# A change to a kernel

A Trainium2 kernel in Tile for eight cores. Each change is traced through the code before it is run; then its result is given, and at the end why.

## The inputs

From the reference program:

~~~python
D_MODEL = 1024
BATCH = 1
SEQ = 256
DEPTH = 2
GRID_W = 64
CTX_LEN = 256
GLA_HEADS = 4
GLA_DK = 32
GLA_DV = 64
GLA_GATE_RANK = 16
GLA_GATE_NORM = 16.0
GLA_CHUNK = 64
GQA_HEADS = 8
GQA_KV_HEADS = 2
GQA_GROUP = GQA_HEADS // GQA_KV_HEADS
GQA_HD = 64
DIFF_HEADS = 4
DIFF_QK = 32
DIFF_V = 64
ROPE_THETA = 10000.0
Q_BLOCK = 128
NORM_EPS = 1e-6
MIX_WIDTH = GLA_HEADS * GLA_DV + GQA_HEADS * GQA_HD + DIFF_HEADS * DIFF_V
IN_WIDTHS = (GLA_HEADS * GLA_DK, GLA_HEADS * GLA_DK, GLA_HEADS * GLA_DV, GLA_HEADS * GLA_DV,
             GLA_GATE_RANK, GLA_GATE_RANK,
             GQA_HEADS * GQA_HD, GQA_KV_HEADS * GQA_HD, GQA_KV_HEADS * GQA_HD,
             DIFF_HEADS * 2 * DIFF_QK, DIFF_HEADS * 2 * DIFF_QK, DIFF_HEADS * DIFF_V)
IN_WIDTH = sum(IN_WIDTHS)
D_FF = 2816
N_EXPERTS = 8
TOP_K = 2
D_FF_EXPERT = 3584
N_DENSE = (DEPTH + 1) // 2
N_MOE = DEPTH // 2
kernel_name = "hybrid_gla_gqa_diffattn_moe_dit_block"
~~~

The reference program's inputs, by name, type and shape, before any split over the cores:

~~~text
x: bfloat16 [1, 256, 1024]
c: bfloat16 [1, 1024]
ctx: bfloat16 [1, 256, 1024]
c_ctx: bfloat16 [1024]
w_mod: bfloat16 [2, 1024, 6144]
b_mod: bfloat16 [2, 6144]
norm_mix: bfloat16 [2, 1024]
norm_ffn: bfloat16 [2, 1024]
w_in: bfloat16 [2, 1024, 2336]
w_out: bfloat16 [2, 1024, 1024]
gla_a2_f: bfloat16 [2, 16, 128]
gla_ab_f: bfloat16 [2, 128]
gla_a2_b: bfloat16 [2, 16, 128]
gla_ab_b: bfloat16 [2, 128]
gla_norm: bfloat16 [2, 64]
gqa_q_norm: bfloat16 [2, 64]
gqa_k_norm: bfloat16 [2, 64]
diff_lam_q1: bfloat16 [2, 32]
diff_lam_k1: bfloat16 [2, 32]
diff_lam_q2: bfloat16 [2, 32]
diff_lam_k2: bfloat16 [2, 32]
diff_norm: bfloat16 [2, 64]
ffn_gate: bfloat16 [1, 1024, 2816]
ffn_up: bfloat16 [1, 1024, 2816]
ffn_down: bfloat16 [1, 2816, 1024]
moe_router: bfloat16 [1, 1024, 8]
moe_gate: bfloat16 [1, 8, 1024, 3584]
moe_up: bfloat16 [1, 8, 1024, 3584]
moe_down: bfloat16 [1, 8, 3584, 1024]
norm_f: bfloat16 [1024]
~~~

## The kernel

This version passes the check below. Parts that the changes do not touch are left out, as marked.

~~~python
import math
import numpy as np
import concourse.bass as bass
from concourse import mybir
F32 = mybir.dt.float32
BF = mybir.dt.bfloat16
H16 = mybir.dt.float16
AF = mybir.ActivationFunctionType
OP = mybir.AluOpType
AX = mybir.AxisListType
ET = mybir.EngineType
GRP = [list(range(8))]
ALL = ("core_a", "core_b", "hbm")
EPS = 1e-6
CAP0 = 80
CAP = 96
KB = 1024
def input_shard_spec():
    return {
        "w_mod": (None, ALL, None),
        "ffn_gate": (None, None, ALL),
        "ffn_up": (None, None, ALL),
# ... lines 23 to 58 left out
def kernel(tc, ins, outs):
    nc = tc.nc
    V, S, G, PE, SP = nc.vector, nc.scalar, nc.gpsimd, nc.tensor, nc.sync
    from contextlib import ExitStack
    with ExitStack() as es:
        mem = es.enter_context(tc.sbuf_pool(name="mem", bufs=1))
        pp = es.enter_context(tc.psum_pool(name="pp", bufs=8))
        with tc.manual_schedule(engines={ET.PE, ET.Activation, ET.DVE, ET.SP}):
            _body(tc, nc, V, S, G, PE, SP, ins, outs, mem, pp)
def _body(tc, nc, V, S, G, PE, SP, ins, outs, mem, pp):
    cnt = [0]
    def T(name, shape, dt, off):
        assert off % 32 == 0, (name, off)
        n = 1
        for d in shape[1:]:
            n *= d
        nb = n * mybir.dt.size(dt)
        assert off + nb <= 208 * KB, (name, off, nb)
        return mem.tile(shape, dt, name=name, tag=name, offset=off)
    class Region:
        def __init__(self, lo, hi, *more):
            self.p, self.hi, self.more = lo, hi, list(more)
        def __call__(self, name, shape, dt):
            n = 1
            for d in shape[1:]:
                n *= d
            nb = (n * mybir.dt.size(dt) + 31) // 32 * 32
            while self.p + nb > self.hi and self.more:
                self.p, self.hi = self.more.pop(0)
            t = T(name, shape, dt, self.p)
            self.p += nb
            assert self.p <= self.hi, (name, self.p, self.hi)
            return t
    def ps(dt=F32):
        cnt[0] += 1
        return pp.tile([128, 512 if dt == F32 else 1024], dt, name=f"ps{cnt[0]}", tag="ps")
    def mm(out, lhsT, rhs, start=True, stop=True):
        return PE.matmul(out, lhsT, rhs, start=start, stop=stop)
    def warm(n, a=None, b=None):
        p = ps()
        for _ in range(n):
            mm(p[:], fg[:, 0, 0:128] if a is None else a, fu[:].rearrange("p k n -> p (k n)")[:, 0:512] if b is None else b)
    FR32 = mybir.dt.float32r
    def mmr(out, lhsT, rhs, start=True, stop=True):
        return PE.matmul(out, lhsT.bitcast(FR32), rhs.bitcast(FR32), start=start, stop=stop)
    def act(out, in_, f, **kw):
        return S.activation(out, in_, f, **kw)
    def bc(ap, axis, n):
        ap = ap.unsqueeze(axis)
        sh = list(ap.shape)
        sh[axis] = n
        return ap.broadcast_to(sh)
    def sync_after(dma, ins_):
        tc.add_manual_dep(dma.ins, ins_.ins.name, mybir.DependencyInfo(mybir.DependencyClass.Sync, mybir.DependencyReason.DATA), reason="pace loads")
    def bcast(out_ap, in_ap, pat, kind="rearrange", stream="x", **kw):
        with tc.collective(replica_groups=GRP, shared_outs=[out_ap], sems=1, stream=stream) as cc:
            (r,) = cc.sems
            inc = cc.remote_dma_broadcast_einops(out_ap, in_ap, remote_sem=r, **{kind: pat}, **kw)
            cc.wait_inc(r, inc, acquire=[out_ap])
# ... lines 118 to 122 left out
    MO = 36 * KB
    GS = 24 * KB
    x_d, ctx_d = ins["x"], ins["ctx"]
    def acopy(o, i):
        act(o, i, AF.Copy)
# ... lines 128 to 130 left out
    wm = [zA("wm0a", [128, 2048], BF), zA("wm0b", [128, 4096], BF), T("wm1", [128, 6144], BF, 60 * KB)]
# ... lines 132 to 135 left out
    NW = 544
# ... lines 137 to 140 left out
    HOFF = 108 * KB
    Hs = [T(f"H{l}", [128, 2, 8, 512], H16, HOFF) for l in range(2)]
    WT = [T("WT0", [128, 8, NW], BF, 132 * KB + 512), T("WT1", [128, 8, NW], BF, 124 * KB)]
# ... lines 144 to 165 left out
    triT = tabc[:, 0:128]
# ... lines 167 to 173 left out
    VA = per("VA", [128, 2], F32)
# ... lines 175 to 187 left out
    def vload(t, r0, n, src, c0=0, c1=128):
        SP.dma_start(out=t[r0:r0 + n, c0:c1], in_=src)
# ... lines 190 to 195 left out
    WCOL = [
# ... lines 197 to 201 left out
    def load_wt(l, i0, i1):
        wv = ins["w_in"][l].rearrange("(k p) n -> p k n", p=128)
        for i, (dst, src, n_) in enumerate(WCOL[i0:i1]):
            d = SP.dma_start(out=WT[l][:, :, dst:dst + n_], in_=wv[:, :, bass.ds(src, n_)])
            if i == 0:
                first = d
        return first
    def dup_wt(l):
        for dst in (288, 352):
            (G.tensor_copy if l else acopy)(WT[l][:, :, dst:dst + 32], WT[l][:, :, dst - 32:dst])
# ... lines 212 to 217 left out
    def small_loads():
        vload(vec2, 48, 8, ins["norm_f"][:].rearrange("(k p) -> k p", p=128))
        for r0, nm, c0, c1 in ((68, "gqa_q_norm", 0, 64), (70, "gqa_k_norm", 0, 64), (72, "diff_norm", 64, 128), (76, "gla_norm", 0, 32)):
            vload(vec2, r0, 2, ins[nm][:, :], c0, c1)
        for i, nm in enumerate(("diff_lam_q1", "diff_lam_k1", "diff_lam_q2", "diff_lam_k2")):
            SP.dma_start(out=lamr[0:1, i], in_=ins[nm][:, :].rearrange("l d -> (l d)").unsqueeze(0))
    def load_a2(l):
        a = a2b[l]
        SP.dma_start(out=a[0:16, 64:96], in_=ins["gla_a2_f"][l])
        SP.dma_start(out=a[16:32, 96:128], in_=ins["gla_a2_b"][l])
        SP.dma_start(out=a[32:33, 64:96], in_=ins["gla_ab_f"][l].unsqueeze(0))
        SP.dma_start(out=a[32:33, 96:128], in_=ins["gla_ab_b"][l].unsqueeze(0))
    def load_wo(l):
        return SP.dma_start(out=wo[l][:], in_=ins["w_out"][l].rearrange("(k p) n -> p k n", p=128))
    idb = per("idb", [128, 128], BF)
    idh = per("idh", [128, 128], H16)
    trib = per("trib", [128, 128], BF)
    ones = per("ones", [1, 128], F32)
    c64 = per("c64", [128, 64], F32)
# ... lines 237 to 240 left out
    def rsq(out, in_, r0=0, r1=128):
        act(out, in_, AF.Ln, bias=epst[r0:r1])
        act(out, out, AF.Exp, scale=-0.5)
    VT = per("VT", [128, 78], F32)
    BT = per("BT", [128, 96], F32)
    XB = {}
    MG = [per(f"MG{l}", [128, 48, 2], F32) for l in range(2)]
    Aa, Af = [None, None], [None, None]
    gf64 = per("gf64", [128, 8, 2], F32)
    mgr = Region(102 * KB, 108 * KB)
    def mod_mm(w, pm):
        for j in range(w.shape[1] // 128):
            mm(pm[:, 4 * j:4 * j + 4], w[:, 128 * j:128 * j + 128], cT[:])
        return pm
    def mod_x(l, j0, j1, pm):
        nj = j1 - j0
        mp = per(f"mp{l}{j0}", [128, nj, 2], F32)
        pmv = pm[:, 0:4 * nj].rearrange("p (b f) -> p b f", f=4)
        V.tensor_copy(mp[:], pmv[:, :, 0:2])
        last = V.tensor_tensor(mp[:], mp[:], pmv[:, :, 2:4], OP.add)
        mg = XB["mg", l, j0] = mgr(f"mg{l}{j0}", [128, 8, 2 * nj], F32)
        bcast(mg[:], mp[:].rearrange("p b w -> p (b w)"), "R p f -> S p R f", kind="repeat", stream="m")
        return last
    def mod_r(l, j0, j1):
        d = MG[l][:, j0:j1]
        V.tensor_reduce(d.rearrange("p b w -> p (b w)"), XB["mg", l, j0][:].rearrange("p r f -> p f r"), AX.X, OP.add)
        return V.tensor_tensor(d, d, bc(BT[:, 48 * l + j0:48 * l + j1], 2, 2), OP.add)
    def mod_a(l):
        a1 = per(f"Aa{l}", [128, 8, 2], F32)
        V.tensor_scalar(a1[:], MG[l][:, 8:16], 1.0, None, OP.add)
        V.tensor_tensor(a1[:], a1[:], bc(VT[:, 16 + 8 * l:24 + 8 * l], 2, 2), OP.mult)
        Aa[l] = a1
    def mod_f(l):
        a2 = per(f"Af{l}", [128, 8, 2], F32)
        V.tensor_scalar(a2[:], MG[l][:, 32:40], 1.0, None, OP.add)
        V.tensor_tensor(a2[:], a2[:], bc(VT[:, 32 + 8 * l:40 + 8 * l], 2, 2), OP.mult)
        Af[l] = a2
        if l == 0:
            V.tensor_scalar(gf64[:], MG[0][:, 40:48], 64.0, None, OP.mult)
# ... lines 280 to 284 left out
    XS_, CS_ = slice(0, 256), slice(256, 512)
    pm0 = mod_mm(wm[0], ps())
    mp0_i = mod_x(0, 0, 16, pm0)
    V.tensor_copy(idb[:], ident)
    V.tensor_copy(idh[:], ident)
    for a in a2b:
        G.tensor_copy(a[64:96, 32:64], ident[64:96, 64:96])
    for t_, sl in ((Kt, CS_), (Qt, CS_), (Kx, XS_), (Qx, XS_)):
# ... lines 293 to 305 left out
    PE.transpose(pv_[:, 0:128], vec[:], idb[:])
    warm(14, wm[0][:, 0:128], wm[0][:, 0:512])
    sync_after(load_wt(0, 0, 11), mp0_i)
    SP.dma_start(out=tab[:], in_=tab_d[:, 128:1024])
# ... lines 310 to 312 left out
    small_loads()
    SP.dma_start(out=wm[1][:], in_=ins["w_mod"][0, :, 2048:6144])
    SP.dma_start(out=tabc[:], in_=tab_d[:, 1024:1408])
    SP.dma_start(out=wm[2][:], in_=ins["w_mod"][1])
    load_a2(1)
    SP.dma_start(out=rtb[:], in_=ins["moe_router"][0].rearrange("(k p) e -> p k e", p=128))
# ... lines 319 to 330 left out
    def ssq(g):
        a, b = 2 * g, 2 * g + 1
        act(sqj[0][:], xr[:, a], AF.Square, scale=1.0 / 32, accum_out=ssx[:, a:a + 1])
        V.tensor_tensor_reduce(out=sqj[1][:], in0=xr[:, b], in1=xr[:, b], scale=1.0 / 1024, scalar=0.0, op0=OP.mult, op1=OP.add, accum_out=ssx[:, b:b + 1])
    def ssr(g):
        rsq(ssx[:, 2 * g:2 * g + 2], ssx[:, 2 * g:2 * g + 2])
    def xnorm(g, i):
        for t in (2 * g + i,):
            if t == 1:
                act(xn[t][:], xr[:, t], AF.Copy, scale=ssx[:, t:t + 1])
            else:
                V.tensor_scalar(xn[t][:], xr[:, t], ssx[:, t:t + 1], None, OP.mult)
    pts = {}
    def h0_pe(c2, g):
        pt = pts[c2, g] = ps()
        for ci in range(2):
            c = 2 * c2 + ci
            for t in range(2):
                PE.transpose(pt[:, 256 * ci + 128 * t:256 * ci + 128 * t + 128], xn[2 * g + t][:, 128 * c:128 * c + 128], ident)
    def h0_ev(c2, g):
        H = Hs[0]
        xt = xt_[c2]
        sl = slice(256 * g, 256 * g + 256)
        for ci in range(2):
            c = 2 * c2 + ci
            src = pts[c2, g][:, 256 * ci:256 * ci + 256]
            if g and c2 == 3:
                V.tensor_scalar(xt[:, ci], src, Aa[0][:, c, g:g + 1], MG[0][:, c, g:g + 1], OP.mult, OP.add)
            else:
                act(xt[:, ci], src, AF.Identity, bias=MG[0][:, c, g:g + 1], scale=Aa[0][:, c, g:g + 1])
        G.tensor_copy(H[:, 0, 2 * c2:2 * c2 + 2, sl], xt[:])
    def h0_lo(c2, g):
        H = Hs[0]
        xt = xt_[c2]
        sl = slice(256 * g, 256 * g + 256)
        cc_ = slice(2 * c2, 2 * c2 + 2)
        V.tensor_tensor(H[:, 1, cc_, sl], xt[:], H[:, 0, cc_, sl], OP.subtract)
# ... lines 368 to 373 left out
    xnorm(0, 1)
    mod_r(0, 0, 16)
    mod_a(0)
    for c2 in range(4):
# ... lines 378 to 382 left out
    def late_consts():
        pv2 = ps(BF)
        PE.transpose(pv2[:, 0:128], vec2[:], idb[:])
        V.tensor_copy(VT[:, 48:56], pv2[:, 48:56])
        V.tensor_copy(VT[:, 68:78], pv2[:, 68:78])
        V.memset(wcol[:, 0:2], 32 ** -0.5)
        V.memset(wcol[:, 2:4], 1.0)
        V.tensor_scalar(wcol[0:64, 0:2], VT[0:64, 68:70], 0.125, None, OP.mult)
        V.tensor_copy(wcol[0:64, 2:4], VT[0:64, 70:72])
        for l in range(2):
            V.tensor_scalar(dnw[:, l:l + 1], VT[:, 72 + l:73 + l], 1.0 - lam0[l], None, OP.mult)
    def own_x():
        pxo = ps(BF)
        for c in range(8):
            PE.transpose(pxo[:, 64 * c:64 * c + 64], xo[:, 128 * c:128 * c + 128], idb[0:64, 0:64])
        act(xT[:].rearrange("p c t -> p (c t)"), pxo[:, 0:512], AF.Copy)
    def lam():
        lamp = per("lamp", [1, 2, 64], F32)
        V.tensor_tensor(lamp[:], lamr[:, 0::2], lamr[:, 1::2], OP.mult)
        lams = per("lams", [1, 4], F32)
        V.tensor_reduce(lams[:], lamp[:].rearrange("o i (l d) -> o (i l) d", l=2), AX.X, OP.add)
        lame = per("lame", [1, 4], F32)
        act(lame[:], lams[:], AF.Exp)
        yield
        lamd = per("lamd", [1, 2], F32)
        V.tensor_tensor(lamd[:], lame[:, 2:4], lame[:, 0:2], OP.subtract)
        lamn = per("lamn", [1, 2], F32)
        for l in range(2):
            V.tensor_scalar(lamn[:, l:l + 1], lamd[:, l:l + 1], -lam0[l], None, OP.add)
        plam = ps()
        last = mm(plam[:, 0:2], ones[0:1, :], lamn[:])
        yield last
        V.tensor_copy(nlam[:], plam[:, 0:2])
        V.tensor_copy(trib[:], triT)
    stt_ = per("stt", [128, 12, 4], F32)
    ownR = [Region(26 * KB, 36 * KB), Region(132 * KB + 512, 141 * KB)]
    def mix(l):
        at = Region(AT0, KQ0, (KQ0 + 6 * KB, 208 * KB))
        n = f"_{l}"
        nq = 512 if l == 0 else 256
        nt = nq // 128
        W = WT[l]
        H = Hs[l]
        bP = [at(f"P{l}_{i}", [128, 512], H16) for i in range(4)]
        bT = [at(f"PT{l}_{i}", [128, 512], H16) for i in range(4)]
        bD = [at(f"D{l}_{i}", [128, 128], H16) for i in range(4)]
        sqk = at("sqk" + n, [64, 512], F32)
        sqq = at("sqq" + n, [64, nq], F32)
        K2 = at("K2" + n, [96, 256], F32)
        Q2 = at("Q2" + n, [96, 256], F32)
        va = at("va" + n, [128, 4, 160], H16)
        Lg = at("Lg" + n, [128, 512], F32)
        Ep = at("Ep" + n, [128, 512], F32)
        Em = at("Em" + n, [128, 512], F32)
        sc = at("sc" + n, [128, 512], F32)
        kd = at("kd" + n, [128, 512], F32)
        qd = at("qd" + n, [128, nq], F32)
        kr = at("kr" + n, [128, 4, 64], F32)
        vg = at("vg" + n, [128, 4, 32], F32)
        KV = at("KV" + n, [128, 8, 32], F32)
        dec = at("dec" + n, [128, 8], F32)
        At = at("At" + n, [128, 4, 128], H16)
        A2 = at("A2" + n, [128, 4, 128], H16)
        os_ = at("os" + n, [32, nq], F32)
        ng = nq // 256
        OG = at("OG" + n, [32, 8, 2, ng, 32], F32)
        def ogv(i, g):
            return OG[:, :, i, g]
        def tv(ap):
            return ap.rearrange("p (s t) -> p s t", t=32)
        OAs = [at(f"OA{g}" + n, [128, 256], F32) for g in range(nq // 256)]
        rcol = at("rcol" + n, [128, 4], F32)
        Bk, Bq, B2, B3 = ps(), ps(), ps(), ps()
        ALL_, XS, CS = slice(0, 512), slice(0, 256), slice(256, 512)
        QS = slice(0, nq)
        gp = {}
        def stat(j):
            return stt_[:, (8 if l else 0) + j]
        def projk(c, hl, cols=ALL_):
            i_ = mm(Bk[:, cols], W[:, c, 128:256], H[:, hl, c, cols], c == 0 and hl == 0, c == 7 and hl == 1)
            if cols == CS:
                XB.setdefault(("first", l), i_)
        def projq(c, hl, cols=QS):
            mm(Bq[:, cols], W[:, c, 0:128], H[:, hl, c, cols], c == 0 and hl == 0, c == 7 and hl == 1)
        def proj3(c, cols=ALL_):
            mm(B3[:, cols], W[:, c, 256:384], H[:, 0, c, cols], c == 0, c == 7)
        def vproj(tp):
            pvv = gp["v", tp] = ps()
            for t2 in range(2):
                t = 2 * tp + t2
                for c in range(8):
                    mm(pvv[:, 160 * t2:160 * t2 + 160], H[:, 0, c, 128 * t:128 * t + 128], W[:, c, 384:544], c == 0, c == 7)
        def vevac(tp):
            pvw = gp["v", tp][:, 0:320].rearrange("p (t n) -> p t n", t=2)
            act(va[:, 2 * tp:2 * tp + 2], pvw, AF.Copy)
            act(vg[:, 2 * tp:2 * tp + 2], pvw[:, :, 0:32], AF.Copy)
        def k_sq(sl):
            act(sqk[:, sl], Bk[0:64, sl], AF.Square)
        def k_ss(sl):
            if "pk" not in gp:
                gp["pk"] = ps()
            mmr(gp["pk"][0:64, sl], c64[0:64, 0:64], sqk[:, sl])
        def k_r(sl):
            rsq(Rk[0:64, sl], gp["pk"][0:64, sl], 0, 64)
        def k_t(sl):
            V.scalar_tensor_tensor(Kt[0:96, sl], Bk[0:96, sl], wcol[:, 2 + l:3 + l], Rk[:, sl], OP.mult, OP.mult)
        def k_rope_pe():
            gp["rk"] = ps()
            mm(gp["rk"][0:96, XS], perm[0:96, 0:96], Kt[0:96, XS])
        def k_rope():
            V.tensor_tensor(K2[:], Kt[0:96, XS], cosT[0:96], OP.mult)
            V.tensor_tensor(Kx[0:96], gp["rk"][0:96, XS], sinT[0:96], OP.mult)
            V.tensor_tensor(Kx[0:96], Kx[0:96], K2[:], OP.add)
        def q_t():
            act(Qt[0:96, QS], Bq[0:96, QS], AF.Copy, scale=wcol[:, l:l + 1])
            act(sqq[:, QS], Bq[0:64, QS], AF.Square)
        def q_rope_pe():
            gp["rq"] = ps()
            mm(gp["rq"][0:96, XS], perm[0:96, 0:96], Qt[0:96, XS])
        def q_pr():
            gp["pr"] = ps()
            for t in range(nt):
                mmr(gp["pr"][:, 2 * t:2 * t + 2], sqq[0:64, 128 * t:128 * t + 128], c64[0:64, 0:2])
        def q_rope():
            V.tensor_tensor(Q2[:], Qt[0:96, XS], cosT[0:96], OP.mult)
            V.tensor_tensor(Qx[0:96], gp["rq"][0:96, XS], sinT[0:96], OP.mult)
            V.tensor_tensor(Qx[0:96], Qx[0:96], Q2[:], OP.add)
        def q_r():
            rsq(rcol[:, 0:nt], gp["pr"][:, 0:2 * nt:2])
        def g_p4(sl):
            V.tensor_copy(p4[0:32, sl], Bk[96:128, sl])
            if sl.start < nq:
                V.tensor_copy(p4[64:96, sl], Bq[96:128, sl])
        def g_z(sl):
            mm(B2[:, sl], a2b[l][:], p4[:, sl])
        def g_ls(sl):
            act(Lg[:, sl], B2[:, sl], AF.Abs)
            act(Lg[:, sl], Lg[:, sl], AF.Exp, scale=-1.0)
            act(Lg[:, sl], Lg[:, sl], AF.Ln, bias=1.0)
        def g_mn(sl):
            V.scalar_tensor_tensor(Lg[:, sl], B2[:, sl], 0.0, Lg[:, sl], OP.min, OP.subtract)
        def scan_f(sl):
            V.tensor_tensor_scan(sc[64:96, sl], Em_c[64:96, sl], Lg[64:96, sl], 0.0, OP.mult, OP.add)
        def scan_b(sl):
            rv = slice(sl.stop - 1, sl.start - 1 if sl.start else None, -1)
            V.tensor_tensor_scan(sc[96:128, rv], Em_c[96:128, rv], Lg[96:128, rv], 0.0, OP.mult, OP.add)
        def decays(sl, q):
            act(Em[64:128, sl], sc[64:128, sl], AF.Exp, scale=-1.0 / 16)
            act(Ep[64:128, sl], sc[64:128, sl], AF.Exp, scale=1.0 / 16)
            if q:
                act(Ep[32:64, QS], Lg[32:64, QS], AF.Exp)
        def kdqd(sl, q):
            V.tensor_tensor(kd[64:128, sl], B3[64:128, sl], Em[64:128, sl], OP.mult)
            if q:
                V.scalar_tensor_tensor(qd[64:128, QS], B3[0:64, QS], 32 ** -0.5, Ep[64:128, QS], OP.mult, OP.mult)
            cs = slice(sl.start // 64, sl.stop // 64)
            V.tensor_copy(dec[64:96, cs], Ep[64:96, sl.start + 63:sl.stop:64])
            V.tensor_copy(dec[96:128, cs], Ep[96:128, sl.start:sl.stop:64])
        def kr_pe(sl):
            pkr = gp["kr"] = ps()
            for t in range(sl.start // 128, sl.stop // 128):
                PE.transpose(pkr[:, 64 * t:64 * t + 64], kd[64:128, 128 * t:128 * t + 128], ident[64:128, 64:128])
        def kr_ev(sl):
            t0, t1 = sl.start // 128, sl.stop // 128
            act(kr[:, t0:t1].rearrange("p t d -> p (t d)"), gp["kr"][:, 64 * t0:64 * t1], AF.Copy)
        def a_pe():
            AFp, ABp = gp["A"] = ps(), ps()
            for t in range(nt):
                c_ = slice(128 * t, 128 * t + 128)
                mm(AFp[:, c_], kd[64:96, c_], qd[64:96, c_])
                mm(ABp[:, c_], kd[96:128, c_], qd[96:128, c_])
        def a_ev():
            AFp, ABp = gp["A"]
            V.tensor_tensor(At[:, 0:nt], AFp[:, QS].rearrange("p (t c) -> p t c", t=nt), bc(mfT, 1, nt), OP.mult)
            V.tensor_tensor(A2[:, 0:nt], ABp[:, QS].rearrange("p (t c) -> p t c", t=nt), bc(mbT, 1, nt), OP.mult)
        def kv_pe(sl):
            kvf, kvb = gp["kv"] = ps(), ps()
            for ch in range(sl.start // 64, sl.stop // 64):
                t, hf = ch // 2, 64 * (ch % 2)
                dst = kvf if ch % 2 == 0 else kvb
                mm(dst[64:128, 64 * t:64 * t + 32], kr[hf:hf + 64, t, :], vg[hf:hf + 64, t, :])
        def kv_ev(sl):
            decb = bc(dec[64:128], 2, 32)
            t0, t1 = sl.start // 128, sl.stop // 128
            for i, kvp in enumerate(gp["kv"]):
                c_ = slice(2 * t0 + i, 2 * t1 + i - 1, 2)
                V.tensor_tensor(KV[64:128, c_], kvp[64:128, 64 * t0:64 * t1].rearrange("p (t e) -> p t e", e=64)[:, :, 0:32], decb[:, c_], OP.mult)
        def states():
            fo = [4, 5, 6, 7, 0, 1, 2, 3]
            bo = [7, 6, 5, 4, 3, 2, 1, 0]
            for i in range(7):
                for (E_, lo, hi, od) in ((V, 64, 96, fo), (V, 96, 128, bo)):
                    a, b = od[i], od[i + 1]
                    E_.scalar_tensor_tensor(St[lo:hi, b], St[lo:hi, a], dec[lo:hi, a:a + 1], KV[lo:hi, a], OP.mult, OP.add)
        def rs():
            V.tensor_tensor(Ep[32:64, QS], B2[32:64, QS], Ep[32:64, QS], OP.mult)
        def o_pe1():
            oT = gp["o"] = ps()
            for t in range(nt):
                c_ = slice(128 * t, 128 * t + 128)
                mm(oT[0:32, c_], va[:, t, 0:32], At[:, t, :], t == 0, False)
                mm(oT[0:32, c_], va[:, t, 0:32], A2[:, t, :], False, False)
        def o_pe2():
            for ch in range(nq // 64):
                c2 = slice(64 * ch, 64 * ch + 64)
                mm(gp["o"][0:32, c2], St[64:128, ch, :], qd[64:128, c2], False, ch == nq // 64 - 1)
        def o_ev():
            act(os_[:, QS], gp["o"][0:32, QS], AF.Square)
            for g in range(nq // 256):
                sl = slice(256 * g, 256 * g + 256)
                V.scalar_tensor_tensor(ogv(0, g), tv(gp["o"][0:32, sl]), VT[0:32, 76 + l:77 + l], tv(Ep[32:64, sl]), OP.mult, OP.mult)
        def o_ss():
            pss = ps()
            mmr(pss[0:32, QS], c64[0:32, 0:32], os_[:, QS])
            for g in range(nq // 256):
                act(ogv(1, g), tv(pss[0:32, 256 * g:256 * g + 256]), AF.Copy)
        def send_g():
            RB = ownR[0](f"RB{l}", [32, 8, 2 * ng * 32], F32)
            bcast(RB[:], OG[:].rearrange("p s i g t -> p s (i g t)"), "R p S f -> S p R f", stream="g")
            RBv = RB[:].rearrange("p r (i g t) -> p r i g t", i=2, g=ng)
            for g in range(ng):
                XB["RB", l, g] = RBv[:, :, :, g]
        oap = [None, None]
        sps, ptps = {}, {}
        def jg(j):
            return j // 4, (j // 2) % 2, j % 2
        def nk(j):
            return 256 if j >= 4 else 512
        def score(pr, halves=(0, 1)):
            g, qt, _ = jg(2 * pr)
            if 2 * pr not in sps:
                sps[2 * pr], sps[2 * pr + 1] = ps(), ps()
            s0, s1 = sps[2 * pr], sps[2 * pr + 1]
            if g == 0:
                q_ = slice(128 * qt, 128 * qt + 128)
                for (dst, ksrc, kc) in [((XS, Kx, XS), (CS, Kt, CS))[h_] for h_ in halves]:
                    for sp, r in ((s0, slice(0, 64)), (s1, slice(64, 128))):
                        mm(sp[:, dst], Qx[r, q_], ksrc[r, kc])
            else:
                q_ = slice(256 + 128 * qt, 384 + 128 * qt)
                for sp, r in ((s0, slice(0, 64)), (s1, slice(64, 128))):
                    mm(sp[:, XS], Qt[r, q_], Kt[r, CS])
        def rmax(j):
            g, qt, m = jg(j)
            st = stat(j)
            V.tensor_reduce(st[:, 0:1], sps[j][:, 0:nk(j)], AX.X, OP.max, negate=True)
            if m == 0:
                V.tensor_tensor(st[:, 0:1], st[:, 0:1], rcol[:, 2 * g + qt:2 * g + qt + 1], OP.mult)
        def expo(j):
            g, qt, m = jg(j)
            st = stat(j)
            kw = {"scale": rcol[:, 2 * g + qt:2 * g + qt + 1]} if m == 0 else {}
            act(bP[j % 4][:, 0:nk(j)], sps[j][:, 0:nk(j)], AF.Exp, bias=st[:, 0:1], accum_out=st[:, 2:3], **kw)
        def diag(j):
            st = stat(j)
            V.reciprocal(st[:, 3:4], st[:, 2:3])
            V.tensor_scalar(bD[j % 4][:], idh[:], st[:, 3:4], None, OP.mult)
        def transp(j):
            p = ptps[j] = ps()
            for kt in range(nk(j) // 128):
                mm(p[:, 128 * kt:128 * kt + 128], bP[j % 4][:, 128 * kt:128 * kt + 128], bD[j % 4][:])
        def evac(j):
            act(bT[j % 4][:, 0:nk(j)], ptps[j][:, 0:nk(j)], AF.Copy)
        def pvm(j):
            g, qt, m = jg(j)
            if oap[g] is None:
                oap[g] = ps()
            nkt = nk(j) // 128
            qc = slice(128 * qt, 128 * qt + 128)
            for kt in range(nkt):
                mm(oap[g][64 * m:64 * m + 64, qc], va[:, 2 * g + kt, 32 + 64 * m:96 + 64 * m], bT[j % 4][:, 128 * kt:128 * kt + 128], kt == 0, kt == nkt - 1)
        def send_a(g):
            V.tensor_copy(OAs[g][:], oap[g][:, 0:256])
            RA = XB["RA", l, g] = ownR[g](f"RA{l}{g}", [128, 8, 32], F32)
            bcast(RA[:], OAs[g][:].rearrange("p (s t) -> p s t", s=8), "R p S t -> S p R t", stream="xc"[g])
        if l == 0:
            lg_ = lam()
            def pr_(c2, cols):
                for hl in range(2):
                    for c in (2 * c2, 2 * c2 + 1):
                        projk(c, hl, cols)
                        projq(c, hl, cols)
            h0_ev(0, 0)
            ssr(1)
            xnorm(1, 0)
            h0_lo(0, 0)
            xnorm(1, 1)
            h0_ev(1, 0)
            h0_lo(1, 0)
            pr_(0, XS)
# ... lines 673 to 684 left out
            for c2 in range(4):
                h0_ev(c2, 1)
                h0_lo(c2, 1)
                if c2 == 3:
                    next(lg_)
                pr_(c2, CS)
            next(lg_)
            late_consts()
            k_sq(ALL_)
            act(sqq[:, QS], Bq[0:64, QS], AF.Square)
            g_p4(ALL_)
# ... lines 696 to 700 left out
            for c in range(2, 4):
                proj3(c)
            g_z(ALL_)
            g_ls(ALL_)
            k_t(ALL_)
            for c in range(4, 7):
                proj3(c)
            q_rope_pe()
            q_pr()
            proj3(7)
            k_rope_pe()
            vproj(0)
            q_rope()
            k_rope()
            g_mn(ALL_)
            scan_f(ALL_)
            scan_b(ALL_)
            score(0)
            for _ in lg_:
                pass
            q_r()
            own_x()
            vproj(1)
            vevac(0)
            score(1)
            vevac(1)
            decays(ALL_, False)
            rmax(0)
            expo(0)
            kdqd(ALL_, True)
            kr_pe(ALL_)
            rmax(1)
            kr_ev(ALL_)
            kv_pe(ALL_)
            expo(1)
            act(Ep[32:64, QS], Lg[32:64, QS], AF.Exp)
            rmax(2)
            diag(0)
            rmax(3)
            kv_ev(ALL_)
            a_pe()
            diag(1)
            transp(0)
            states()
            expo(2)
            transp(1)
            evac(0)
            a_ev()
            evac(1)
            expo(3)
            pmb = mod_mm(wm[1], ps())
            pvm(0)
            pvm(1)
            diag(2)
            diag(3)
            rs()
            transp(2)
            transp(3)
            o_pe1()
            o_pe2()
            evac(2)
            evac(3)
            mod_x(0, 16, 48, pmb)
            o_ev()
            o_ss()
            score(2)
            pvm(2)
            pvm(3)
            send_g()
            rmax(4)
            expo(4)
            rmax(5)
            expo(5)
            score(3)
            send_a(0)
            XB["lamd"] = mod_r(0, 16, 48)
            diag(4)
            diag(5)
            rmax(6)
            expo(6)
            transp(4)
            transp(5)
            def ctx_tail():
                rmax(7)
                expo(7)
                evac(4)
                evac(5)
                yield
                diag(6)
                diag(7)
                transp(6)
                transp(7)
                pvm(4)
                pvm(5)
                evac(6)
                evac(7)
                yield
                pvm(6)
                pvm(7)
                send_a(1)
                yield
            return ctx_tail
        else:
            def pk_(sl):
                for c in range(8):
                    for hl in range(2):
                        projk(c, hl, sl)
            def p3_(sl):
                for c in range(8):
                    proj3(c, sl)
            def layer1(fo1):
                def step():
                    next(fo1, None)
                for c in range(8):
                    for hl in range(2):
                        projq(c, hl)
                step()
                moe_load(2, after=XB["pf", 1], part=(0,))
                step()
                q_t()
                pk_(XS)
                q_rope_pe()
                step()
                step()
                q_pr()
                g_p4(XS)
                k_sq(XS)
                g_z(XS)
                p3_(XS)
                k_ss(XS)
                q_rope()
                q_r()
                k_r(XS)
                g_ls(XS)
                vproj(0)
                k_t(XS)
                g_mn(XS)
                k_rope_pe()
                vevac(0)
                k_rope()
                scan_f(XS)
                scan_b(XS)
                pk_(CS)
                g_p4(CS)
                k_sq(CS)
                p3_(CS)
                k_ss(CS)
                k_r(CS)
                decays(XS, True)
                k_t(CS)
                score(0, (0,))
                g_z(CS)
                score(0, (1,))
                g_ls(CS)
                kdqd(XS, True)
                g_mn(CS)
                kr_pe(XS)
                score(1)
                scan_f(CS)
                scan_b(CS)
                kr_ev(XS)
                rmax(0)
                expo(0)
                rmax(1)
                decays(CS, False)
                expo(1)
                kdqd(CS, False)
                vproj(1)
                kr_pe(CS)
                a_pe()
                diag(0)
                diag(1)
                kr_ev(CS)
                vevac(1)
                rmax(2)
                expo(2)
                kv_pe(XS)
                kv_ev(XS)
                rmax(3)
                expo(3)
                kv_pe(CS)
                kv_ev(CS)
                a_ev()
                transp(0)
                transp(1)
                evac(0)
                evac(1)
                o_pe1()
                states()
                diag(2)
                diag(3)
                rs()
                transp(2)
                transp(3)
                evac(2)
                evac(3)
                o_pe2()
                o_ev()
                pvm(0)
                pvm(1)
                o_ss()
                send_g()
                pvm(2)
                pvm(3)
                send_a(0)
                warm(5, wgs[0][:, 0, 0:128], wgs[1][:, 0])
            return layer1
    def rr(*gens):
        gens = [g for g in gens]
        while gens:
            for g in list(gens):
                try:
                    next(g)
                except StopIteration:
                    gens.remove(g)
    X1 = {}
    NV = {}
    def wout(l, g, xin):
        own = ownR[g]
        RA, RB = XB["RA", l, g], XB["RB", l, g]
        n = f"{l}{g}"
        cat = own("cat" + n, [128, 8, 32], H16)
        ssp = own("ssp" + n, [32, 4, 32], F32)
        dd = own("dd" + n, [128, 4, 32], F32)
        dq_ = own("dq" + n, [128, 4, 32], F32)
        XB["dd", l, g] = V.scalar_tensor_tensor(dd[64:128], RA[64:128, 1::2], nlam[64:128, l:l + 1], RA[64:128, 0::2], OP.mult, OP.add)
        act(dq_[64:128], dd[64:128], AF.Square)
        V.tensor_tensor(ssp[:], RB[:, 0::2, 1], RB[:, 1::2, 1], OP.add)
        yield
        pd = ps()
        XB["pd", l] = mmr(pd[64:128, 0:128], c64[64:128, 0:64], dq_[64:128].rearrange("p h t -> p (h t)"))
        V.tensor_copy(cat[0:64, 2:6], RA[0:64, 0::2])
        V.tensor_copy(cat[64:128, 2:6], RA[0:64, 1::2])
        rsq(ssp[:], ssp[:], 0, 32)
        yield
        rsq(dq_[64:128].rearrange("p h t -> p (h t)"), pd[64:128, 0:128], 64, 128)
        for j in range(4):
            V.tensor_tensor(cat[32 * j:32 * j + 32, 0:2], RB[:, j::4, 0], ssp[:, j // 2::2], OP.mult)
        yield
        for j in range(2):
            V.scalar_tensor_tensor(cat[64 * j:64 * j + 64, 6:8], dd[64:128, j::2], dnw[64:128, l:l + 1], dq_[64:128, j::2], OP.mult, OP.mult)
        py = ps()
        ko = [2, 3, 4, 5, 0, 1, 6, 7]
        for kk in ko:
            for c in range(8):
                mm(py[:, 32 * c:32 * c + 32], wo[l][:, kk, 128 * c:128 * c + 128], cat[:, kk], kk == ko[0] and c == 0, kk == ko[-1] and c == 7)
        if l:
            warm(4, wgs[0][:, 0, 0:128], wgs[1][:, 0])
        yield
        X1[l, g] = resid(xin, py, MG[l][:, 16:24, g], f"x{l}1_{g}")
        yield
    def resid(xin, psrc, gate, name, reg=None):
        x1 = x01[int(name[-1])] if name[:3] == "x01" else (reg or per)(name, [128, 8, 32], F32)
        V.tensor_tensor(x1[:], psrc[:, 0:256].rearrange("p (c t) -> p c t", c=8), bc(gate, 2, 32), OP.mult)
        V.tensor_tensor(x1[:], x1[:], xin, OP.add)
        return x1
    def norm_mod(x1, A_, B_, name, reg, out16=None):
        v = reg(name, [128, 8, 32], F32)
# ... lines 959 to 962 left out
        NV[name], NV[name + "u"] = v, u
        yield
        V.tensor_reduce(r1[:], v[:].rearrange("p c t -> p t c"), AX.X, OP.add)
        p = ps()
        mmr(p[:, 0:32], c1k[:], r1[:])
        yield
        rsq(r1[:], p[:, 0:32])
        yield
        if B_ is None:
            V.tensor_tensor(out16 if out16 is not None else v[:], u[:], bc(r1[:], 1, 8), OP.mult)
            return
        w = reg(name + "w", [128, 8, 32], F32) if name == "v2" else u
        V.tensor_tensor(w[:], u[:], bc(r1[:], 1, 8), OP.mult)
# ... lines 976 to 981 left out
    FP = [fb(f"FP{g}", [128, 8, 8, 32], H16) for g in (1, 0)][::-1]
    FR = [(fb, fb1)[g](f"FR{g}", [128, 8, 256], H16) for g in range(2)]
# ... lines 984 to 986 left out
    def ffn_in(g):
        own = ownR[g]
        h2 = own(f"h2{g}", [128, 256], H16)
        yield from norm_mod(X1[0, g], Af[0][:, :, g], MG[0][:, 24:32, g], f"v0{g}", own, h2[:].rearrange("p (c t) -> p c t", c=8))
        bcast(H2[g][:].rearrange("p r c t -> p r (c t)"), h2[:], "R p f -> S p R f", kind="repeat", stream="xc"[g])
    PGS = {}
    def ffn_up_mm(g):
        pgs = {}
        for b in range(3):
            m = 128 if b < 2 else 96
            for nm, w in (("g", fg), ("u", fu)):
                if b != 1:
                    pgs[nm, b] = ps()
                p = pgs[nm, b - b % 2]
                sl = slice(256 * (b % 2), 256 * (b % 2) + 256)
                for c in range(8):
                    i_ = mm(p[0:m, sl], w[:, c, 128 * b:128 * b + m], H2[g][:, :, c, :], c == 0, c == 7)
                    PGS.setdefault(("first", g), i_)
                    if c % 4 == 3:
                        yield
        PGS[g] = pgs
    def ffn_act(g):
        pgs = PGS[g]
        for b, m, k in ((0, 128, 2), (2, 96, 1)):
            act(sg[g][0:m, b:b + k].rearrange("p b t -> p (b t)"), pgs["g", b][0:m, 0:256 * k], AF.Silu)
            XB["am", g] = V.scalar_tensor_tensor(am[g][0:m, b:b + k].rearrange("p b t -> p (b t)"), pgs["u", b][0:m, 0:256 * k], 1.0 / 64, sg[g][0:m, b:b + k].rearrange("p b t -> p (b t)"), OP.mult, OP.mult)
    def ffn_down_(g):
        for c2 in range(4):
# ... lines 1015 to 1023 left out
            else:
                V.tensor_copy(FP[g][:, :, 2 * c2:2 * c2 + 2], src)
            yield
        bcast(FR[g][:], FP[g][:].rearrange("p s c t -> p s (c t)"), "R p S f -> S p R f", stream="xc"[g])
    X2 = {}
    def ffn_out(g):
        pf = ps()
        for k in range(8):
            XB["pf", g] = mm(pf[:, 0:256], idh[:], FR[g][:, k], k == 0, k == 7)
        X2[g] = resid(X1[0, g][:], pf, gf64[:, :, g], f"x2_{g}")
        own = (fb, fb1)[g]
        hp = own(f"hp{g}", [128, 2, 8, 32], H16)
        yield from norm_mod(X2[g], Aa[1][:, :, g], MG[1][:, 0:8, g], f"v1{g}", own)
        v = NV[f"v1{g}"]
        act(hp[:, 0], v[:], AF.Copy)
        V.tensor_tensor(hp[:, 1], v[:], hp[:, 0], OP.subtract)
        H = Hs[1]
        Hv = H[:].rearrange("p h c (g r t) -> p g (h c) r t", g=2, r=8)[:, g]
        hv = hp[:].rearrange("p h c t -> p (h c) t")
        with tc.collective(replica_groups=GRP, shared_outs=[H[:, :, :, 256 * g:256 * g + 256]], sems=1, stream="xc"[g]) as cc:
            (r,) = cc.sems
            inc = 0
            for h in range(2):
                fs = slice(8 * h, 8 * h + 8)
                inc += cc.remote_dma_broadcast_einops(Hv[:, fs], hv[:, fs], remote_sem=r, repeat="R p f t -> S p f R t")
            cc.wait_inc(r, inc, acquire=[H[:, :, :, 256 * g:256 * g + 256]])
    wgs, wus, wds = [], [], []
    for gi in range(7):
        o = MO + gi * GS
        wgs.append(T(f"mg_{gi}", [128, 8, 512], BF, o))
        wus.append(T(f"mu_{gi}", [128, 8, 512], BF, o + 8 * KB))
        wds.append(T(f"md_{gi}", [128, 4, 1024], BF, o + 16 * KB))
    def moe_load(gi, after=None, part=(0, 1, 2)):
        cs = slice(512 * gi, 512 * gi + 512)
        pr = [(wgs[gi], ins["moe_gate"][0, 0][:, cs]), (wus[gi], ins["moe_up"][0, 0][:, cs]), (wds[gi], ins["moe_down"][0, 0][cs, :])]
        for i in part:
            d = SP.dma_start(out=pr[i][0][:], in_=pr[i][1].rearrange("(k p) n -> p k n", p=128))
            if after is not None:
                sync_after(d, after)
                after = None
    def seq(*gs):
        for g in gs:
            yield from g
    ctx_tail = mix(0)()
    moe_load(0, after=XB["lamd"], part=(0,))
    def lag(n):
        for _ in range(n):
            yield
    def late():
        yield
        yield
        mod_f(0)
        yield
        yield
        pm1 = mod_mm(wm[2], ps())
        yield from lag(5)
        mod_x(1, 0, 48, pm1)
    rr(seq(wout(0, 0, xT[:, :, 0:32]), ffn_in(0), lag(4), ffn_up_mm(0)), late(), seq(ctx_tail, lag(6), wout(0, 1, xT[:, :, 32:64]), ffn_in(1)))
    S.preload_act_table_set("silu_and_others")
    ffn_act(0)
    rr(ffn_down_(0))
    mod_r(1, 0, 48)
    mod_a(1)
    mod_f(1)
    rtf = per("rtf", [128, 8, 8], F32)
    V.tensor_copy(rtf[:], rtb[:])
    Bb = per("Bb", [128, 8, 32], F32)
    V.tensor_copy(Bb[:], bc(MG[1][:, 24:32, 0], 2, 32))
    brt = per("brt", [32, 8], F32)
    moe_load(0, after=PGS["first", 0], part=(1, 2))
    moe_load(1, after=XB["am", 0], part=(0,))
    fo0 = ffn_out(0)
    rr(ffn_up_mm(1), seq(lag(9), (next(fo0) for _ in range(1))))
    moe_load(1, after=XB["pf", 0], part=(1, 2))
    next(fo0)
    ffn_act(1)
    S.preload_act_table_set("natural_log_exp_and_others")
    next(fo0)
    rr(ffn_down_(1), fo0)
    pbr = ps()
    for c in range(8):
        mm(pbr[0:32, 0:8], Bb[:, c], rtf[:, c], c == 0, c == 7)
    V.tensor_copy(brt[:], pbr[0:32, 0:8])
    warm(6)
    ownR[0] = Region(26 * KB, 36 * KB)
    mix(1)(ffn_out(1))
    sync_after(load_wo(1), XB[("first", 1)])
    moe_load(2, part=(1, 2))
    moe_load(3, part=(0, 1))
    rr(wout(1, 0, X2[0][:]))
    moe_load(3, after=XB["pd", 1], part=(2,))
    moe_load(4, part=(0,))
    x3 = X1[1, 0]
    mo = Region(180 * KB, 204 * KB)
    h3 = mo("h3", [128, 8, 32], H16)
    HR = mo("HR", [32, 1024], H16)
    CW = mo("CW", [32, 8], F32)
    lg = mo("lg", [32, 8], F32)
    l8 = mo("l8", [32, 8], F32)
    le = mo("le", [32, 8], F32)
    lt = per("lt", [32, 4], F32)
    CE = mo("CE", [128, 2, 8], F32)
    HS = T("HS", [128, 2, 1024], H16, db0)
    def router():
        pl = ps()
        u, v = NV["v2u"], NV["v2"]
        for c in range(8):
            mm(pl[0:32, 8:9], v[:, c], c1k[:, 0:1], c == 0, False)
        for c in range(8):
            mm(pl[0:32, 0:8], u[:, c], rtf[:, c], False, c == 7)
        yield
        rsq(lt[:, 3:4], pl[0:32, 8:9], 0, 32)
        V.scalar_tensor_tensor(lg[:], pl[0:32, 0:8], lt[:, 3:4], brt[:], OP.mult, OP.add)
        yield
        V.max(l8[:], lg[:])
        V.tensor_scalar(lt[:, 0:1], l8[:, 0:1], -1.0, None, OP.mult)
# ... lines 1140 to 1155 left out
    for h in range(2):
        ph = ps(H16)
        phs.append(ph)
        for c in range(4):
            PE.transpose(ph[0:32, 128 * c:128 * c + 128], h3[:, 4 * h + c], idh[:])
    next(ro, None)
    act(HR[:, 0:512], phs[0][0:32, 0:512], AF.Copy)
    V.tensor_copy(HR[:, 512:1024], phs[1][0:32, 0:512])
    bcast(HS[:], HR[:], "R (p a) f -> S (R p) a f", kind="repeat", stream="x", sizes={"a": 2, "p": 16})
    S.preload_act_table_set("silu_and_others")
    warm(5, wgs[0][:, 0, 0:128], wgs[1][:, 0])
    ce = per("ce", [128, 2], F32)
    mk = per("mk", [128, 2], F32)
# ... lines 1169 to 1173 left out
    pq = ps()
    mm(pq[:, 0:1], trib[:], mkb[:, 0:1])
    mm(pq[:, 1:2], trib[:], mkb[:, 1:2], True, False)
    mm(pq[:, 1:2], oneb[:], mkb[:, 0:1], False, True)
    mm(pq[:, 2:3], oneb[:], mkb[:, 0:1], True, False)
    mm(pq[:, 2:3], oneb[:], mkb[:, 1:2], False, True)
    pos = per("pos", [128, 2], F32)
    cnti = per("cnti", [1, 1], mybir.dt.int32)
# ... lines 1182 to 1187 left out
    ST = mr("ST", [CAP, 8, 16, 2], BF)
# ... lines 1189 to 1191 left out
    OT = [fin(f"OT{h}", [128, 4 * CAP], BF) for h in range(2)]
    OR = [fin(f"OR{h}", [CAP, 512], BF) for h in range(2)]
    EP = [T(f"EP{h}", [128, 8, 4, 32], BF, db0 + 4128 + 2048 * h) for h in range(2)]
    ER = [T(f"ER{h}", [128, 8, 128], BF, dx0 + 2048 * h) for h in range(2)]
    def gather(base):
# ... lines 1197 to 1215 left out
        for a in range(2):
            PE.transpose(pst[0:n, 128 * a:128 * a + 128], selc[:, a, 0:n], idh[:])
        V.tensor_copy(ST[0:n].rearrange("k r p a -> k a r p"), pst[0:n, 0:256].rearrange("k (a r p) -> k a r p", a=2, r=8))
        return i_
    def experts(n, first):
        po = [ps(), ps()]
        def down(gi):
            am_ = amm[gi % 2]
            for h in range(2):
                for b in range(4):
                    for c in range(4):
                        mm(po[h][:, n * c:n * c + n], wds[gi][:, b, 512 * h + 128 * c:512 * h + 128 * c + 128], am_[:, n * b:n * b + n], gi == 0 and b == 0 and c == 0, gi == 6 and b == 3 and c == 3)
# ... lines 1228 to 1265 left out
    moe_load(4, after=sel_i, part=(1, 2))
    for gi in range(5, 7):
        moe_load(gi)
    with tc.If(cntv <= CAP0) as few:
        experts(CAP0, True)
    with few.Else():
        experts(CAP, True)
        with tc.If(cntv > CAP):
            for base in (CAP, 2 * CAP):
                gather(base)
                experts(min(CAP, 256 - base), False)
    fin = Region(MO, MO + 40 * KB)
    S.preload_act_table_set("natural_log_exp_and_others")
    warm(8, idb[:], wds[6][:, 0, 0:512])
    pe_ = ps()
    for h in range(2):
# ... lines 1282 to 1292 left out
    for h in range(2):
        cs = slice(512 * h, 512 * h + 512)
        zr = fin(f"zr{h}", [32, 512], BF)
        ZO = fin(f"ZO{h}", [128, 2, 512], BF)
# ... lines 1297 to 1306 left out
~~~

## The check

Each version is built for the chip and then run in the instruction-level simulator with its race detector on. The run must end, and the outputs must be finite and agree with the reference within bounds. A version can fail by a data race, a semaphore race, a deadlock, NaN or inf, wrong values, a read of memory that it has not written, or a refusal by the build. The simulator fills memory that was never written with NaN and refuses most reads of bytes that still belong to an earlier tile. Tile gives a tile its slot at its first write; tiles of one tag take their slots in the order in which the code first writes them, while other ready work may be reordered; a deadlock over slots is found when the kernel is built.

## Change 1, to the kernel above

~~~diff
--- before.py
+++ after.py
@@ -413,7 +413,6 @@
         last = mm(plam[:, 0:2], ones[0:1, :], lamn[:])
         yield last
         V.tensor_copy(nlam[:], plam[:, 0:2])
-        V.tensor_copy(trib[:], triT)
     stt_ = per("stt", [128, 12, 4], F32)
     ownR = [Region(26 * KB, 36 * KB), Region(132 * KB + 512, 141 * KB)]
     def mix(l):
@@ -636,7 +635,7 @@
         def diag(j):
             st = stat(j)
             V.reciprocal(st[:, 3:4], st[:, 2:3])
-            V.tensor_scalar(bD[j % 4][:], idh[:], st[:, 3:4], None, OP.mult)
+            return V.tensor_scalar(bD[j % 4][:], idh[:], st[:, 3:4], None, OP.mult)
         def transp(j):
             p = ptps[j] = ps()
             for kt in range(nk(j) // 128):
@@ -733,48 +732,49 @@
             kr_ev(ALL_)
             kv_pe(ALL_)
             expo(1)
+            a_pe()
             act(Ep[32:64, QS], Lg[32:64, QS], AF.Exp)
             rmax(2)
+            rmax(3)
             diag(0)
-            rmax(3)
+            diag(1)
+            expo(2)
+            expo(3)
+            warm(1, H[:, 0, 0, 0:128], H[:, 0, 1])
+            transp(0)
+            transp(1)
+            a_ev()
             kv_ev(ALL_)
-            a_pe()
-            diag(1)
-            transp(0)
+            evac(0)
+            evac(1)
+            diag(2)
+            diag(3)
+            o_pe1()
             states()
-            expo(2)
-            transp(1)
-            evac(0)
-            a_ev()
-            evac(1)
-            expo(3)
-            pmb = mod_mm(wm[1], ps())
+            transp(2)
+            transp(3)
             pvm(0)
             pvm(1)
-            diag(2)
-            diag(3)
-            rs()
-            transp(2)
-            transp(3)
-            o_pe1()
-            o_pe2()
             evac(2)
             evac(3)
-            mod_x(0, 16, 48, pmb)
-            o_ev()
-            o_ss()
-            score(2)
+            rs()
+            warm(2, H[:, 0, 0, 0:128], H[:, 0, 1])
             pvm(2)
             pvm(3)
+            score(2)
+            o_pe2()
+            o_ev()
+            send_a(0)
+            o_ss()
             send_g()
+            score(3)
+            pmb = mod_mm(wm[1], ps())
+            mod_x(0, 16, 48, pmb)
             rmax(4)
             expo(4)
             rmax(5)
             expo(5)
-            score(3)
-            send_a(0)
-            XB["lamd"] = mod_r(0, 16, 48)
-            diag(4)
+            XB["lamd"] = diag(4)
             diag(5)
             rmax(6)
             expo(6)
@@ -801,105 +801,108 @@
                 yield
             return ctx_tail
         else:
-            def pk_(sl):
+            def pk_(sl, hl):
                 for c in range(8):
-                    for hl in range(2):
-                        projk(c, hl, sl)
+                    projk(c, hl, sl)
+            def pq_(hl):
+                for c in range(8):
+                    projq(c, hl)
             def p3_(sl):
                 for c in range(8):
                     proj3(c, sl)
             def layer1(fo1):
                 def step():
                     next(fo1, None)
-                for c in range(8):
-                    for hl in range(2):
-                        projq(c, hl)
+                pq_(0)
                 step()
                 moe_load(2, after=XB["pf", 1], part=(0,))
+                pq_(1)
                 step()
-                q_t()
-                pk_(XS)
-                q_rope_pe()
+                pk_(XS, 0)
                 step()
                 step()
-                q_pr()
+                pk_(XS, 1)
+                q_t()
                 g_p4(XS)
                 k_sq(XS)
+                p3_(XS)
                 g_z(XS)
-                p3_(XS)
+                q_rope_pe()
                 k_ss(XS)
+                q_pr()
                 q_rope()
-                q_r()
                 k_r(XS)
                 g_ls(XS)
+                q_r()
                 vproj(0)
                 k_t(XS)
                 g_mn(XS)
                 k_rope_pe()
+                scan_f(XS)
+                scan_b(XS)
                 vevac(0)
                 k_rope()
-                scan_f(XS)
-                scan_b(XS)
-                pk_(CS)
+                decays(XS, True)
+                kdqd(XS, True)
+                kr_pe(XS)
+                a_pe()
+                kr_ev(XS)
+                kv_pe(XS)
+                a_ev()
+                kv_ev(XS)
+                pk_(CS, 0)
+                pk_(CS, 1)
+                k_sq(CS)
                 g_p4(CS)
-                k_sq(CS)
                 p3_(CS)
+                g_z(CS)
                 k_ss(CS)
+                score(0, (0,))
+                g_ls(CS)
                 k_r(CS)
-                decays(XS, True)
+                g_mn(CS)
+                scan_f(CS)
                 k_t(CS)
-                score(0, (0,))
-                g_z(CS)
+                scan_b(CS)
                 score(0, (1,))
-                g_ls(CS)
-                kdqd(XS, True)
-                g_mn(CS)
-                kr_pe(XS)
+                vproj(1)
                 score(1)
-                scan_f(CS)
-                scan_b(CS)
-                kr_ev(XS)
                 rmax(0)
-                expo(0)
+                decays(CS, False)
+                kdqd(CS, False)
+                kr_pe(CS)
                 rmax(1)
-                decays(CS, False)
-                expo(1)
-                kdqd(CS, False)
-                vproj(1)
-                kr_pe(CS)
-                a_pe()
-                diag(0)
-                diag(1)
                 kr_ev(CS)
                 vevac(1)
+                kv_pe(CS)
+                expo(0)
+                expo(1)
+                diag(0)
+                kv_ev(CS)
+                diag(1)
+                states()
+                transp(0)
+                transp(1)
+                o_pe1()
                 rmax(2)
+                evac(0)
+                evac(1)
                 expo(2)
-                kv_pe(XS)
-                kv_ev(XS)
+                pvm(0)
+                pvm(1)
+                o_pe2()
+                rs()
+                o_ev()
                 rmax(3)
                 expo(3)
-                kv_pe(CS)
-                kv_ev(CS)
-                a_ev()
-                transp(0)
-                transp(1)
-                evac(0)
-                evac(1)
-                o_pe1()
-                states()
+                o_ss()
+                send_g()
                 diag(2)
                 diag(3)
-                rs()
                 transp(2)
                 transp(3)
                 evac(2)
                 evac(3)
-                o_pe2()
-                o_ev()
-                pvm(0)
-                pvm(1)
-                o_ss()
-                send_g()
                 pvm(2)
                 pvm(3)
                 send_a(0)
@@ -1072,11 +1075,13 @@
     def late():
         yield
         yield
+        yield
+        mod_r(0, 16, 48)
         mod_f(0)
         yield
         yield
         pm1 = mod_mm(wm[2], ps())
-        yield from lag(5)
+        yield from lag(4)
         mod_x(1, 0, 48, pm1)
     rr(seq(wout(0, 0, xT[:, :, 0:32]), ffn_in(0), lag(4), ffn_up_mm(0)), late(), seq(ctx_tail, lag(6), wout(0, 1, xT[:, :, 32:64]), ffn_in(1)))
     S.preload_act_table_set("silu_and_others")
@@ -1087,6 +1092,7 @@
     mod_f(1)
     rtf = per("rtf", [128, 8, 8], F32)
     V.tensor_copy(rtf[:], rtb[:])
+    V.tensor_copy(trib[:], triT)
     Bb = per("Bb", [128, 8, 32], F32)
     V.tensor_copy(Bb[:], bc(MG[1][:, 24:32, 0], 2, 32))
     brt = per("brt", [32, 8], F32)
~~~

### Trace

**Step 1. The hunks.**
- `lam`: the copy `V.tensor_copy(trib[:], triT)` is removed.
- `diag`: it now returns its last instruction.
- Layer 0 of `mix`: `a_pe` moves ahead of `kv_ev`. Two `warm` calls read `H`. `pmb`/`mod_x(0, 16, 48, pmb)` go after `send_a(0)` and `send_g()`. `send_a(0)` precedes `send_g()`. `XB["lamd"]` becomes `diag(4)`, and `mod_r(0, 16, 48)` leaves.
- Layer 1: `pk_` takes `hl`, `pq_` is new, and the GLA work on XS up to `kv_ev(XS)` runs before `pk_(CS, ...)`. Tag `ps` is affected throughout.
- `late`: a third `yield`, then `mod_r(0, 16, 48)` before `mod_f(0)`; `lag(5)` becomes `lag(4)`.
- Top level: the `trib` copy lands after the `rtf` copy.

**Step 2. Does anything read `trib` before its new write?** The only printed reads are `mm(pq[:, 0:1], trib[:], mkb[:, 0:1])` and the line after, both past `mix(1)`. The copy is on V before `mix(1)`. Its source is `tabc[:, 0:128]`, loaded by `SP.dma_start(out=tabc[:], ...)`. Where `tabc` lies is not printed, so whether a later tile has taken its bytes by then cannot be settled here. No printed tile is shown to overlap it.

**Step 3. `diag` and `XB["lamd"]`.** `sync_after` uses `.ins` of its arguments. `V.tensor_scalar` hands back the same kind of object as the `V.tensor_tensor` that `mod_x` and `mod_r` already returned. The edge only paces `moe_load(0, ..., part=(0,))`, and `diag(4)` precedes it in the code without depending on that load. No cycle.

**Step 4. Layer 0, live `ps` tiles out of 8.**
- After `expo(1)`: B2 (for `rs`), sps 2 and 3, kvf, kvb. That is 5; Bk, Bq, B3, rq, rk, pr, the v tiles, plam and pxo have had their last reads.
- `a_pe` gives 7. `expo(2)` and `expo(3)` drop it to 5 before `warm(1, ...)`, which needs one passing tile (6).
- `transp(0)` and `transp(1)`: 7 with the warm tile gone, 8 with it. `a_ev`, `kv_ev`, `evac(0)`, `evac(1)` leave B2.
- `o_pe1`, `transp(2)`, `transp(3)`, `pvm(0)`: B2, o, two ptps, oap, so 5. `evac` and `rs` leave 2.
- `warm(2)`, `score(2)`, `o_ss`, `score(3)` and `pmb` stay at or below 6.

All releases stand earlier in the code than the tile needing them, so no slot cycle forms here.

**Step 5. Layer 0 data order.** `transp(0)` needs `expo(0)` and `diag(0)`: both precede. `o_pe1` needs At and A2: `a_ev` precedes. `states` follows `kv_ev`, and `o_pe2` follows `states`. `rs` precedes `o_ev`. `expo(4)` rewrites `bP[0]` after `transp(0)` has read it, and `bT[2]`, `bT[3]` are filled before `pvm(2)`, `pvm(3)`.

Does splitting `o_pe1` from `o_pe2` break the sum? Only the `t == 0` matmul has start set. The Trainium skill's PSUM page says bits stay until another `first_mm` in that bank and quadrant, and the matmuls between write other `ps` tiles. The sum holds.

`warm(1, H[:, 0, 0, 0:128], H[:, 0, 1])` is float16 [128,128] against [128,512], one bank of fp32. `h0_ev` fills all 512 columns for `g` 0 and 1 beforehand. Legal and written.

**Step 6. Region order.** `send_a(0)` now takes `RA00` at 26 KiB (1024 B), and `send_g` takes `RB0` behind it (32 × 128 elements per the shape `[32, 8, 128]`, 4096 B). The sum is 5120 B either way, so the later allocations keep their offsets. Every core runs the same order, so remote addresses agree.

The sends now precede the read of `wm[1]` by `mod_mm(wm[1], ps())`. `wm[1]` is `zA("wm0b", [128, 4096], BF)`, and the bounds of `zA` are left out. If `zA` covered 26 to 31 KiB, RA or RB would lie on bytes still needed, and would wait for that read or deadlock. Nothing printed places it there, so this stays an open risk and not a finding. `wm[2]` at 60 to 72 KiB meets only `mg_1` and `mu_1`, loaded after `XB["am", 0]`.

**Step 7. Is `MG[0][:, 16:48]` written before its reads?** The `rr` rounds:
- 1 to 3: `wout` reaches its third yield; `late` takes three yields; `ctx_tail` runs through `send_a(1)`.
- 4: `wout` issues `py`; `late` runs `mod_r` and `mod_f(0)`, which set `Af[0]` and `gf64`.
- 5: `wout` runs `resid`, the first reader of `MG[0][:, 16:24, g]`.
- 6: `ffn_in(0)` evaluates `Af[0][:, :, g]`; `late` issues `pm1`.
- 10: `mod_x(1, 0, 48, pm1)`, after `lag(4)` in rounds 6 to 9.

The reduce follows every core's `mod_x` in each core's code, so no core's send waits on another's `mod_r`. Closed by round 4 preceding round 5. `mgr` still serves 1024 + 2048 + 3072 B, exactly 6 KiB, in the same order.

**Step 8. Layer 1 projections.** `pq_(0)` starts at `c == 0 and hl == 0`, and `pq_(1)` ends at `c == 7 and hl == 1`. The `step()` between them writes pf, another tile. There are still four `step()` calls, all before `pk_(CS, 0)`, so H's CS half is sent as before. `XB["pf", 1]` is set by the first step, before `moe_load(2, ...)` asks for it.

`pk_(CS, 0)` clears Bk's bits across the bank while Bk's XS data is finished; only bits go, and no later matmul adds to XS.

**Step 9. Layer 1 slots.** The tightest point is the early XS chain.
- Bq's last reads are `q_t` and `g_p4(XS)`. Then B3, B2, Bk plus rq, pk, pr: 6.
- `q_rope` and `q_r` drop rq and pr: 4. `vproj(0)` and `k_rope_pe` give 6; `vevac(0)` and `k_rope` return to Bk, B2, B3, pk.
- `kr_pe(XS)`: 5. `a_pe`: 7. `kr_ev(XS)`: 6. `kv_pe(XS)`: 8.

Does the eighth wait for something behind it? It needs kr's slot at most, and `kr_ev` is earlier and already its data source. Exactly eight fit. `a_ev` and `kv_ev` return to 4.

In the CS half, `score(0, (0,))` gives 6, and `k_r` and `k_t` drop pk and Bk. `vproj(1)` and `score(1)` give 7, `kdqd(CS, False)` drops B3, and `kr_pe(CS)` gives 7. After `kr_ev` and `vevac(1)`, `kv_pe(CS)` gives 7. The rest is lower.

**Step 10. Layer 1 values.** `a_pe` uses columns 0 to 255 only (`nt` is 2), which `kdqd(XS, True)` filled. `kv_pe(XS)` reads `vg` tiles 0 and 1 from `vevac(0)`. `kr_ev(XS)` reads `gp["kr"]` before `kr_pe(CS)` rebinds it, and `kv_ev(XS)` does likewise with `gp["kv"]`. `score(0, (1,))` follows `k_t(CS)`. `states` follows `kv_ev(CS)`. `rs` reads `B2[32:64, QS]`, which `g_z(CS)` does not write. `rmax(0)` follows `q_r`.

**Step 11. Weighing.** No certain fault emerged. The riskiest new access is the early `RA00`/`RB0` write ahead of the read of `wm[1]`, whose place is left out. The tightest count, `kv_pe(XS)` at eight tiles, is closed by `kr_ev(XS)` standing before it. The forecast is a pass, with the unseen placement of `zA` and `tabc` as the remaining doubt.

Verdict before the run: it passes the check (chance of passing: 77 in 100).

### Result

The version passed the check.

## Why change 1 passed

A near version read memory that it had not written, or went out of bounds:

~~~text
concourse.bass_interp.WorkerFailure: Worker process crashed during simulation: 1 (exit code 1), 2 (exit code 1), 3 (exit code 1), 5 (exit code 1), 6 (exit code 1), 7 (exit code 1), 8 (exit code 1)
Worker 1 raised RuntimeError: Attempt to read data for sbuf tensor MG0_182 (id: 52) accessed memory that's uninitialized
(The other workers' errors are in this exception's `raised`, and on stderr.)
~~~

From that version to this one (the hunks that bear on the fault; 5 others are left out):

~~~diff
--- before.py
+++ after.py
@@ -1069,5 +1074,4 @@
             yield
     def late():
-        yield
         yield
         yield
~~~

The easiest place to break is the order in `rr`, which runs `wout(0, 0, ...)` before `late()` in each round. `wout` issues `py` in round 4 and yields. In round 5 it calls `resid(xin, py, MG[l][:, 16:24, g], ...)`. The change moved `mod_r(0, 16, 48)`, the writer of `MG[0][:, 16:48]`, out of `mix(0)` into `late`, so that write must come in round 4 or earlier.

With three yields before it, `mod_r` is issued in round 4, ahead of `resid` on the same vector engine, whose order follows the code under `manual_schedule`. `mod_f(0)` follows it, and `ffn_in(0)` reads `Af[0]` only in round 6.

The near version has one more `yield`, which the hunk above removes. Its `mod_r` falls in round 5, where `wout` is served first, so `resid` reads columns nobody has written. The message names `MG0_182` as uninitialized, which fits; it does not name the instruction, but `resid` holds the only printed read of these columns that the extra `yield` puts ahead of their write.

The deciding rule: dependencies follow the order in which instructions are written, so a read placed before the write gets no wait for it.

On a chip. No chip run of this version is shown, and a pass in the simulator leaves that open.

The trace in hindsight. The forecast was right. Step 7 decided it: it put `mod_r` in round 4 and `resid` in round 5, the margin of one round that the near version lost. Recounted, the rounds, the four `step()` calls, the eight tiles at `kv_pe(XS)`, 5120 B and 6 KiB all hold. One detail is false: step 6 counts `RB0` as 32 × 128 elements, while the shape `[32, 8, 128]` puts 8 × 128 = 1024 fp32 values in each partition; the 4096 B it states is right. Step 11 ranked the `RA00`/`RB0` placement as the riskiest access, while the near run failed at the round margin. Steps 2 and 6 left the places of `tabc` and `zA` open because those lines are left out; the pass shows that the simulator met no fault from either.

To carry over. When a write moves into a generator run round-robin with its reader, count the yields of both and the order within a round: the write must fall in an earlier round, or earlier in the same one.
